# Moving the later half of the FFN down-weight block sums from the GpSimd engine to the Vector engine, inside the GLU value/gate phase

A Trainium2 kernel in raw Bass, reviewed for correctness before it was run.

## The reference

~~~python
import math
import jax, jax.numpy as jnp
from jax import lax
import numpy as np
D_MODEL = 1024
BATCH = 1
SEQ = 1024
DEPTH = 1
SSM_GROUP = 16
SSM_STATE = 64
SSM_WIDTH = D_MODEL // 2
SSM_GROUPS = SSM_WIDTH // SSM_GROUP
HEAD_DIM = 64
ATTN_PATTERNS = ((128, 1), (512, 4), (2048, 16))
N_PATTERNS = len(ATTN_PATTERNS)
HEADS_PER_PATTERN = (D_MODEL // 2) // HEAD_DIM
N_ATTN_HEADS = N_PATTERNS * HEADS_PER_PATTERN
ATTN_WIDTH = N_ATTN_HEADS * HEAD_DIM
ATTN_OUT = HEADS_PER_PATTERN * HEAD_DIM
BLOCK = 128
N_IN = SSM_WIDTH + 3 * ATTN_WIDTH + 2 * D_MODEL
D_FF = 2816
CONV_WIDTH = 3
EPS = 1e-6
kernel_name = "hybrid_s5_dilated_attn_convffn"
def rmsnorm(t, g):
    tf = t.astype(jnp.float32)
    return tf * lax.rsqrt(jnp.mean(tf * tf, axis=-1, keepdims=True) + EPS) * g.astype(jnp.float32)
def alibi_slopes():
    i = np.arange(1, N_ATTN_HEADS + 1, dtype=np.float32)
    s = np.exp2(-8.0 * i / N_ATTN_HEADS).astype(np.float32)
    return jnp.asarray(s.reshape(HEADS_PER_PATTERN, N_PATTERNS).T)
def s5_scan(u, lam_re, lam_im, log_dt, b_re, b_im, c_re, c_im, d_skip):
    bsz, l, _ = u.shape
    u = u.astype(jnp.float32).reshape(bsz, l, SSM_GROUPS, SSM_GROUP)
    dt = jnp.exp(log_dt.astype(jnp.float32))[:, None]
    lr = lam_re.astype(jnp.float32)
    li = lam_im.astype(jnp.float32)
    mag = jnp.exp(lr * dt)
    ar = mag * jnp.cos(li * dt)
    ai = mag * jnp.sin(li * dt)
    den = lr * lr + li * li
    cr = ((ar - 1.0) * lr + ai * li) / den
    ci = (ai * lr - (ar - 1.0) * li) / den
    br = b_re.astype(jnp.float32)
    bi = b_im.astype(jnp.float32)
    bbar_re = cr[..., None] * br - ci[..., None] * bi
    bbar_im = cr[..., None] * bi + ci[..., None] * br
    bu_re = jnp.einsum('blgc,gpc->lbgp', u, bbar_re)
    bu_im = jnp.einsum('blgc,gpc->lbgp', u, bbar_im)
    a_re = jnp.broadcast_to(ar, (l, 1, SSM_GROUPS, SSM_STATE))
    a_im = jnp.broadcast_to(ai, (l, 1, SSM_GROUPS, SSM_STATE))
    def combine(e1, e2):
        a1r, a1i, b1r, b1i = e1
        a2r, a2i, b2r, b2i = e2
        return (a2r * a1r - a2i * a1i,
                a2r * a1i + a2i * a1r,
                a2r * b1r - a2i * b1i + b2r,
                a2r * b1i + a2i * b1r + b2i)
    _, _, x_re, x_im = lax.associative_scan(combine, (a_re, a_im, bu_re, bu_im), axis=0)
    y = (jnp.einsum('gcp,lbgp->blgc', c_re.astype(jnp.float32), x_re)
         - jnp.einsum('gcp,lbgp->blgc', c_im.astype(jnp.float32), x_im))
    return y.reshape(bsz, l, SSM_WIDTH) + d_skip.astype(jnp.float32) * u.reshape(bsz, l, SSM_WIDTH)
def dilated_window_attention(q, k, v, slopes, window, dilation):
    b, l, h, dh = q.shape
    n = l // dilation
    reach = window // dilation
    nb = -(-n // BLOCK)
    n_pad = nb * BLOCK
    def strided(t):
        t = t.reshape(b, n, dilation, h, dh).transpose(0, 2, 1, 3, 4)
        t = jnp.pad(t, ((0, 0), (0, 0), (0, n_pad - n), (0, 0), (0, 0)))
        return t.reshape(b, dilation, nb, BLOCK, h, dh)
    def with_prev(t):
        prev = jnp.pad(t, ((0, 0), (0, 0), (1, 0), (0, 0), (0, 0), (0, 0)))[:, :, :-1]
        return jnp.concatenate([prev, t], axis=3)
    qb = strided(q)
    kc = with_prev(strided(k))
    vc = with_prev(strided(v)).astype(jnp.float32)
    s = jnp.einsum('brnqhd,brnkhd->brnhqk', qb, kc).astype(jnp.float32)
    qi = jnp.arange(BLOCK)[:, None]
    ki = jnp.arange(2 * BLOCK)[None, :]
    delta = qi + BLOCK - ki
    key_idx = jnp.arange(nb)[:, None] * BLOCK - BLOCK + jnp.arange(2 * BLOCK)[None, :]
    valid = ((delta >= 0) & (delta <= reach))[None] & (key_idx >= 0)[:, None, :]
    bias = -slopes.astype(jnp.float32)[:, None, None] * (delta * dilation).astype(jnp.float32)[None]
    s = jnp.where(valid[None, None, :, None], s + bias[None, None, None], -jnp.inf)
    m = jnp.max(s, axis=-1, keepdims=True)
    p = jnp.exp(s - m)
    den = jnp.sum(p, axis=-1, keepdims=True)
    o = jnp.einsum('brnhqk,brnkhd->brnqhd', p, vc) / jnp.swapaxes(den, 3, 4)
    lse = jnp.swapaxes((m + jnp.log(den))[..., 0], 3, 4)
    o = o.reshape(b, dilation, n_pad, h, dh)[:, :, :n].transpose(0, 2, 1, 3, 4).reshape(b, l, h, dh)
    lse = lse.reshape(b, dilation, n_pad, h)[:, :, :n].transpose(0, 2, 1, 3).reshape(b, l, h)
    return o, lse
def causal_dwconv(t, w, bias):
    f = t.shape[-1]
    y = lax.conv_general_dilated(
        t.astype(jnp.float32), w.astype(jnp.float32)[:, None, :],
        window_strides=(1,), padding=[(w.shape[0] - 1, 0)],
        dimension_numbers=('NWC', 'WIO', 'NWC'), feature_group_count=f)
    return y + bias.astype(jnp.float32)
def setup_inputs(seed: int = 0) -> dict:
    key = jax.random.key(seed)
    ks = jax.random.split(key, 24)
    f32 = jnp.float32
    def nrm(k, shape, scale):
        return jax.random.normal(k, shape, f32) * scale
    gp = (DEPTH, SSM_GROUPS, SSM_STATE)
    return {
        'x': nrm(ks[0], (BATCH, SEQ, D_MODEL), 1.0),
        'norm_mix_g': 1.0 + nrm(ks[1], (DEPTH, D_MODEL), 0.02),
        'w_in': nrm(ks[2], (DEPTH, D_MODEL, N_IN), D_MODEL ** -0.5),
        'ssm_lambda_re': -0.5 * jnp.exp(nrm(ks[3], gp, 0.05)),
        'ssm_lambda_im': jnp.broadcast_to(jnp.pi * jnp.arange(SSM_STATE, dtype=f32), gp) + nrm(ks[4], gp, 0.01),
        'ssm_log_dt': jax.random.uniform(ks[5], (DEPTH, SSM_GROUPS), f32, math.log(1e-3), math.log(1e-1)),
        'ssm_b_re': nrm(ks[6], (DEPTH, SSM_GROUPS, SSM_STATE, SSM_GROUP), (2 * SSM_GROUP) ** -0.5),
        'ssm_b_im': nrm(ks[7], (DEPTH, SSM_GROUPS, SSM_STATE, SSM_GROUP), (2 * SSM_GROUP) ** -0.5),
        'ssm_c_re': nrm(ks[8], (DEPTH, SSM_GROUPS, SSM_GROUP, SSM_STATE), SSM_STATE ** -0.5),
        'ssm_c_im': nrm(ks[9], (DEPTH, SSM_GROUPS, SSM_GROUP, SSM_STATE), SSM_STATE ** -0.5),
        'ssm_d': nrm(ks[10], (DEPTH, SSM_WIDTH), 1.0),
        'glu_w_val': nrm(ks[11], (DEPTH, SSM_WIDTH, D_MODEL), SSM_WIDTH ** -0.5),
        'glu_w_gate': nrm(ks[12], (DEPTH, SSM_WIDTH, D_MODEL), SSM_WIDTH ** -0.5),
        'q_norm_g': 1.0 + nrm(ks[13], (DEPTH, HEAD_DIM), 0.02),
        'k_norm_g': 1.0 + nrm(ks[14], (DEPTH, HEAD_DIM), 0.02),
        'w_attn_up': nrm(ks[15], (DEPTH, ATTN_OUT, D_MODEL), ATTN_OUT ** -0.5),
        'w_out': nrm(ks[16], (DEPTH, D_MODEL, D_MODEL), D_MODEL ** -0.5),
        'norm_ffn_g': 1.0 + nrm(ks[17], (DEPTH, D_MODEL), 0.02),
        'ffn_w_gate': nrm(ks[18], (DEPTH, D_MODEL, D_FF), D_MODEL ** -0.5),
        'ffn_w_up': nrm(ks[19], (DEPTH, D_MODEL, D_FF), D_MODEL ** -0.5),
        'ffn_conv_w': nrm(ks[20], (DEPTH, CONV_WIDTH, D_FF), CONV_WIDTH ** -0.5),
        'ffn_conv_b': nrm(ks[21], (DEPTH, D_FF), 0.01),
        'ffn_w_down': nrm(ks[22], (DEPTH, D_FF, D_MODEL), D_FF ** -0.5),
    }
def reference(x, norm_mix_g, w_in, ssm_lambda_re, ssm_lambda_im, ssm_log_dt, ssm_b_re, ssm_b_im,
              ssm_c_re, ssm_c_im, ssm_d, glu_w_val, glu_w_gate, q_norm_g, k_norm_g, w_attn_up,
              w_out, norm_ffn_g, ffn_w_gate, ffn_w_up, ffn_conv_w, ffn_conv_b, ffn_w_down):
    b, l, _ = x.shape
    slopes = alibi_slopes()
    scale = HEAD_DIM ** -0.5
    for i in range(DEPTH):
        hmix = rmsnorm(x, norm_mix_g[i])
        proj = hmix @ w_in[i].astype(jnp.float32)
        o1 = SSM_WIDTH
        o2 = o1 + 3 * ATTN_WIDTH
        u_ssm = proj[..., :o1]
        qkv = proj[..., o1:o2].reshape(b, l, 3, N_PATTERNS, HEADS_PER_PATTERN, HEAD_DIM)
        gate_a = jax.nn.sigmoid(proj[..., o2:o2 + D_MODEL])
        gate_b = jax.nn.sigmoid(proj[..., o2 + D_MODEL:])
        y_ssm = jax.nn.gelu(s5_scan(u_ssm, ssm_lambda_re[i], ssm_lambda_im[i], ssm_log_dt[i],
                                    ssm_b_re[i], ssm_b_im[i], ssm_c_re[i], ssm_c_im[i], ssm_d[i]),
                            approximate=False)
        y_a = (y_ssm @ glu_w_val[i].astype(jnp.float32)) * jax.nn.sigmoid(y_ssm @ glu_w_gate[i].astype(jnp.float32))
        q = rmsnorm(qkv[:, :, 0], q_norm_g[i]) * scale
        k = rmsnorm(qkv[:, :, 1], k_norm_g[i])
        v = qkv[:, :, 2]
        outs = []
        lses = []
        for g, (window, dilation) in enumerate(ATTN_PATTERNS):
            o_g, lse_g = dilated_window_attention(q[:, :, g], k[:, :, g], v[:, :, g], slopes[g], window, dilation)
            outs.append(o_g)
            lses.append(lse_g)
        wgt = jax.nn.softmax(jnp.stack(lses, axis=0), axis=0)
        o_attn = jnp.sum(wgt[..., None] * jnp.stack(outs, axis=0), axis=0).reshape(b, l, ATTN_OUT)
        y_b = o_attn @ w_attn_up[i].astype(jnp.float32)
        mixed = (gate_a * y_a + gate_b * y_b) @ w_out[i].astype(jnp.float32)
        x = (x.astype(jnp.float32) + mixed).astype(x.dtype)
        hf = rmsnorm(x, norm_ffn_g[i])
        g_pre = causal_dwconv(hf @ ffn_w_gate[i].astype(jnp.float32), ffn_conv_w[i], ffn_conv_b[i])
        ff = (jax.nn.gelu(g_pre, approximate=False) * (hf @ ffn_w_up[i].astype(jnp.float32))) @ ffn_w_down[i].astype(jnp.float32)
        x = (x.astype(jnp.float32) + ff).astype(x.dtype)
    return x
_drawn_inputs = setup_inputs
def setup_inputs(seed=0):
    import zlib
    import numpy as np
    out = dict(_drawn_inputs(seed))
    spreads = {}
    factors = {'norm_mix_g': 6.747,
     'ssm_lambda_re': 8.0,
     'ssm_lambda_im': 2.804,
     'ssm_log_dt': 2.904,
     'ssm_b_re': 3.929,
     'ssm_b_im': 3.977,
     'ssm_c_re': 3.93,
     'ssm_c_im': 4.009,
     'q_norm_g': 8.0,
     'k_norm_g': 8.0,
     'norm_ffn_g': 3.701,
     'ffn_conv_b': 8.0}
    for name, (base, spread) in spreads.items():
        noise = np.random.default_rng([zlib.crc32(name.encode()), seed]).standard_normal(out[name].shape)
        drawn = base * np.exp(spread * noise) if base else spread * noise
        out[name] = __import__('jax').numpy.asarray(drawn.astype(out[name].dtype))
    for name, factor in factors.items():
        out[name] = (out[name] * factor).astype(out[name].dtype)
    return out
~~~

## The kernel before

This version passed the check below.

Parts that the change does not touch are left out, as marked.

~~~python
from contextlib import ExitStack
import numpy as np
import concourse.bass as bass
from concourse import mybir
F32 = mybir.dt.float32
F32R = mybir.dt.float32r
ALU = mybir.AluOpType
ACT = mybir.ActivationFunctionType
P = 128
T = 1024
D = 1024
KC = D // P
HT = 512
DH = 64
HEADS = 8
HP = HEADS // 2
DIL = (1, 4, 16)
NPAT = len(DIL)
REACH = 128
NEG = -1e30
EPS = 1e-6
SSM_W = 512
NGROUP = 32
GC = 16
NST = 64
CH = 8
NCH = T // CH
GB = 8
FF = 2816
NF = FF // P
EXP_LN_SET = 6
GELU_SET = 10
NU = NF - 2
SLOTS = 7
I_A11, I_A12, I_S2, I_S1, I_S4, I_S3, I_A22 = range(1, SLOTS + 1)
SUMS = 9
# ... lines 37 to 40 left out
RB, RSTEP = 6, 5
LAG = 3
XR = 3
NWARM = 8
NK = NF // 2
STEPS = 7 * NK
RING = 4
# ... lines 48 to 65 left out
def bass_hybrid_block(nc, xT, wblocks, wup, masks, consts, gmix, gffn, gqk, lam, bmat, cmat, dsk, cw, smallc, out):
    ctx = ExitStack()
    with ctx:
        def sem(name):
            return ctx.enter_context(nc.semaphore(name))
        def tensors(stack):
            return lambda name, shape, dt=F32: stack.enter_context(nc.sbuf_tensor(name, shape, dt))
        u_scr = nc.dram_tensor("u_scr", [SSM_W, T], F32).ap()
        y_scr = nc.dram_tensor("y_scr", [SSM_W, T], F32).ap()
        o_scr = nc.dram_tensor("o_scr", [HP, P, T], F32).ap()
        zb_scr = nc.dram_tensor("zb_scr", [KC, P, T], F32).ap()
        x1_scr = nc.dram_tensor("x1_scr", [KC, P, T], F32).ap()
        ff_scr = nc.dram_tensor("ff_scr", [NF, P, T], F32).ap()
        wsum_scr = nc.dram_tensor("wsum_scr", [2, NK, P, T], F32).ap()
        stat_scr = nc.dram_tensor("stat_scr", [2, 2, T], F32).ap()
        wgt_scr = nc.dram_tensor("wgt_scr", [2, 2, T], F32).ap()
        rt_scr = nc.dram_tensor("rt_scr", [NGROUP, NST, 2, NCH + 1], F32).ap()
# ... lines 83 to 98 left out
        with ExitStack() as s:
            sb = tensors(s)
            a12 = sb("a12", [P, 4, HT])
        sb = tensors(ctx)
        gbuf = sb("gbuf", [P, 2, T + 2])
# ... lines 104 to 192 left out
        with ExitStack() as s:
# ... lines 194 to 199 left out
            sb("over_zb", [P, T])
            ws = [sb("ws0", [P, 2, T])]
            sg2 = sb("sg2", [P, 2, HT])
            t2 = sb("t2", [P, 2, HT])
            ws.append(sb("ws1", [P, 2, T]))
        with ExitStack() as s:
            sb = tensors(s)
# ... lines 207 to 249 left out
        LAST = 3 * HP - 1
        bank = [ctx.enter_context(nc.psum_tensor(f"bank{i}", [P, HT], F32)) for i in range(8)]
# ... lines 252 to 295 left out
        ff_in, ff_in0 = o_in + y_in + mask_in, [16] * (HP - 1) + [32] * HP + [16 * HP] * NPAT
        ws_in, ws_done, ws_out = [sem(f"ws_in{i}") for i in range(2)], sem("ws_done"), [sem(f"ws_out{i}") for i in range(2)]
        dw_in, x1r_in = x_in[0:RING], x_in[RING:KC]
        dw_hi, dw_lo, da_hi, da_lo, da_sum, da_sum5, da_sum4 = (
# ... lines 300 to 318 left out
        def down_weight(t):
            q, c = divmod(t, NK)
            if q in (M_1, M_2, M_4):
                rows = wblocks[116 + c + (NK if q != M_1 else 0)]
            else:
                rows = wsum_scr[0 if q in (M_6, M_7) else 1, c]
            return half(rows, 1 if q in (M_4, M_7, M_5) else 0)
        def b_part(c, k, h):
            return half(ff[:, c + NK * k, :], h)
        def down_act(t):
            q, c = divmod(t, NK)
            return b_part(c, *{M_1: (0, 0), M_2: (1, 0), M_6: (0, 0), M_7: (0, 1), M_5: (0, 1), M_4: (1, 0), M_3: (1, 1)}[q])
        def x1_part(d, m, h):
# ... lines 332 to 367 left out
        def _(sp_):
# ... lines 369 to 501 left out
            def load_rows(c):
                if c >= 2:
                    sp_.wait_ge(ws_out[c % 2], 32 * (c // 2))
                for k in range(2):
                    sp_.dma_start(ws[c % 2][:, k, :], wblocks[116 + NK * k + c]).then_inc(ws_in[c % 2], 16)
            def store_sums(c):
                sp_.wait_ge(ws_done, c + 1)
                for k in range(2):
                    sp_.dma_start(wsum_scr[k, c], ws[c % 2][:, k, :]).then_inc(ws_out[c % 2], 16)
            sp_.wait_ge(state_done, HP)
            sp_.wait_ge(osplit, HP)
# ... lines 513 to 520 left out
            for m in range(KC):
                sp_.wait_ge(z_done, 2 * m + 2)
                sp_.dma_start(zb2[:], zb_scr[m]).then_inc(zb_in, 16)
                load(B_VG + m + 2, wblocks[58 + m], m % 2)
                if KC - 1 + m < NK:
                    load_rows(KC - 1 + m)
                if KC - 2 + m < NK:
                    store_sums(KC - 2 + m)
            def save_x1(m):
# ... lines 530 to 563 left out
            for i in range(2):
                sp_.wait_ge(ws_out[i], 32 * ((NK + 1 - i) // 2))
            load_pair(0, 0)
            sp_.wait_ge(lo_done, B_G + 4)
# ... lines 568 to 615 left out
            sp_.wait_ge(prod, SLOTS * NU)
            store_ff(NK - 1, 1)
            for p in range(2):
                sp_.wait_ge(ff_out[p], 16 * NK)
            extra = {}
            for g, h, rows, t0, per in ((4, 0, range(15, 22), 8, 2), (5, 1, range(11, 15), 12, 2), (6, 1, (4, 15, 5, 16), 15, 2),
# ... lines 622 to 633 left out
            for m in range(4):
                store_out(4 + 2 * m, 1, 1, s17[:, m, :])
                store_out(5 + 2 * m, 0, 1, a12[:, m, :])
            for m in range(4):
                store_out(12 + m, 1, 0, osb[:, 4 + m, :])
            sp_.wait_ge(out_done, 16 * 16)
        @block.gpsimd
        def _(pool):
            chain = Chain(pool, pool_c)
            def lo(n, par, cols=1024):
                pool.wait_ge(hi_done, n + 1)
                pool.tensor_tensor(wlo[par][:, 0:cols], raw[par][:, 0:cols], whi[par][:, 0:cols].bitcast(F32),
                                   ALU.subtract).then_inc(lo_done, 1)
            link, tt = chain.link, pool.tensor_tensor
            def cmul(dr, di, ar, ai, br, bi, tmp):
                link(tt(dr, ar, br, ALU.mult))
                link(tt(tmp, ai, bi, ALU.mult))
                link(tt(dr, dr, tmp, ALU.subtract))
                link(tt(di, ai, br, ALU.mult))
                link(tt(tmp, ar, bi, ALU.mult))
# ... lines 654 to 671 left out
            def ssm_ratio():
# ... lines 673 to 680 left out
                link(tt(pr[:, 9], pr[:, 9], li, ALU.mult))
                link(tt(pr[:, 11], pr[:, 11], pr[:, 9], ALU.subtract))
                link(tt(pr[:, 11], pr[:, 11], pr[:, 3], ALU.mult))
            def ssm_coefficients():
# ... lines 685 to 747 left out
                qk_scale(0, 0, 0, 0)
                qk_scale(0, 0, 0, 1)
                pool.wait_ge(small_in, 16)
                chain.link(pool.tensor_scalar(cci[:], cci[:], sgn, None, ALU.mult))
                pool.tensor_scalar(g_a[:].rearrange("p g n -> p n g"), er[:], gns, None, ALU.mult)
                qk_scale(0, 0, 0, 2)
                qk_scale(0, 0, 0, 3)
                ssm_signs()
            def rescale(a, ag, hp, h):
                nm = natural(num[:, :], ag, h)
                if ag == 1:
                    pool.wait_ge(d_read, 2 * a + 1)
                else:
                    pool.wait_ge(merged, 2 * merge_no(hp, ag) + 2)
                pool.wait_ge(ab_in, 32 * (merge_no(hp, ag) + 1))
                chain.link(pool.tensor_tensor(nm, nm, natural(ab[:, 0, :], ag, h), ALU.mult))
            def weigh(a, ag, hp, h):
                nm = natural(num[:, :], ag, h)
                pool.wait_ge(d_read, 2 * a + h + 2)
                pool.tensor_tensor(nm, nm, split2(t_num[:, h, :], ag), ALU.add).then_inc(merged, 1)
            def slot(n, g, b, a, ag, hp):
                par0 = {0: 0, 1: 1, 2: 0}.get(g)
                for j in range(12):
                    if n is not None and j % 4 == 0:
                        k = j // 4 + 1
                        lo(b + k, (par0 + k) % 2)
                    if n is not None and j in (4, 6, 8, 10):
                        qk_scale(n, g, b, (j - 4) // 2)
                    if a and ag != 1 and j in (4, 6):
                        pg, ph, h = (ag + 2) % 3, hp - (ag == 0), j // 2 - 2
                        rescale(a - 1, pg, ph, h)
                        weigh(a - 1, pg, ph, h)
                    if a and ag == 0 and j == 7:
                        pool.wait_ge(merged, 4 * hp + 2)
                        pool.dma_start(o_scr[hp - 1], num[:]).then_inc(pool_dma, 16)
                    if g == 2 and j == 11 and hp < HP - 1:
                        lo(b + 4, 0)
                    if ag == 0 and j == 11 and hp < HP - 1:
                        seeds(hp)
                        rotations(1, 16)
                    if n is None and j == 0:
                        lo(B_E1, 0)
                        pool.wait_ge(prep_b, 2)
                        tb_table(0)
                    if n is None and j == 4:
                        lo(B_E1 + 1, 1)
                        g_table(0)
                if n is None:
                    pool.wait_ge(wgt_done, 2 * HP)
                    gp_table(0)
                    for h in range(2):
                        rescale(a, ag, hp, h)
                        weigh(a, ag, hp, h)
            pool.sem_inc(merged, 2)
            stage_a(pool, first, slot, ublock)
            def e1(it, last=False):
                b = B_E1 + 4 * it
                lo(b + 1, 1, HT)
                lo(b + 2, 0)
                if not last:
                    pool.wait_ge(kt_done, it + 1)
                    tb_table(it + 1)
                lo(b + 3, 1, HT)
                lo(b + 4, 0)
                if not last:
                    pool.wait_ge(y_done, 2 * it + 2)
                    g_table(it + 1)
                    gp_table(it + 1)
            lo(B_E1 + 2, 0, HT)
            lo(B_E1 + 3, 1, HT)
            pool.wait_ge(kt_done, 1)
            tb_table(1)
            lo(B_E1 + 4, 0)
            pool.wait_ge(y_done, 2)
            g_table(1)
            gp_table(1)
            with pool.Fori(1, 3) as it:
                chain.enter(it - 1, 9)
                e1(it)
            chain.leave(2)
            e1(3, last=True)
            pool.sem_inc(z_done, 2)
            def weight_sums(c):
                pool.wait_ge(ws_in[c % 2], 32 * (c // 2 + 1))
                a11, a21, a12, a22 = (half(ws[c % 2][:, k, :], d) for k in range(2) for d in range(2))
                link(tt(a22, a21, a22, ALU.add))
                link(tt(a21, a11, a21, ALU.subtract))
                link(tt(a11, a22, a11, ALU.subtract))
                tt(a12, a12, a11, ALU.subtract).then_inc(ws_done, 1)
            for m in range(KC):
                lo(B_E2 + m + 1, (m + 1) % 2)
                if m > 1:
                    weight_sums(m - 2)
            for m in range(KC):
                lo(B_VG + m + 1, (m + 1) % 2)
                if KC - 2 + m < NK:
                    weight_sums(KC - 2 + m)
                pool.wait_ge(zb_in, 16 * (m + 1))
                for h in range(2):
                    z = half(zt[:, m, :], h)
                    pool.wait_ge(sga_done, 2 * m + h + 1)
                    pool.wait_ge(t2_done, 2 * m + h + 3)
                    chain.link(pool.tensor_tensor(t2[:, h, :], t2[:, h, :], z, ALU.mult))
                    pool.tensor_tensor(z, t2[:, h, :], half(zb2[:], h), ALU.add).then_inc(z_done, 1)
            def add_squares(k, p):
                pool.wait_ge(xsq_done, KC + 2 * k + 2)
                pool.wait_ge(acc_done, k)
                pool.tensor_tensor(ssq[:], ssq[:], sqb1[:, p, :], ALU.add).then_inc(acc_done, 1)
            pool.sem_inc(acc_done, 1)
            lo(B_F + 1, 1)
            lo(B_F + 2, 0)
            with pool.Fori(1, KC // 2) as m2:
                lo(B_F + 2 * m2 + 1, 1)
                add_squares(2 * m2 - 1, 1)
                lo(B_F + 2 * m2 + 2, 0)
                add_squares(2 * m2, 0)
            lo(B_G + 1, 1)
            lo(B_G + 2, 0)
            lo(B_G + 3, 1)
            def rest(i, u, u_par):
                pool.wait_ge(hi_p, SLOTS * u + i)
                pool.tensor_tensor(piece[i][1], weights(u_par)[i], piece[i][0].bitcast(F32), ALU.subtract).then_inc(lo_p, 1)
            for i in range(1, SLOTS + 1):
                rest(i, 0, 0)
            for i in range(1, SLOTS + 1):
                rest(i, 1, 1)
            with pool.Fori(1, NU // 2) as i2:
                for p in range(2):
                    for i in range(1, SLOTS + 1):
                        rest(i, 2 * i2 + p, p)
            for t in range(STEPS):
                pool.wait_ge(dw_hi, t + 1)
                pool.tensor_tensor(dwlo[:, t % RING, :], dw_raw[:, t % RING, :], dwhi[:, t % RING, :].bitcast(F32),
                                   ALU.subtract).then_inc(dw_lo, 1)
        @block.tensor
        def _(pe):
            def mm3(ps, par, w0, k_list, hi, lo_, h, start, stop):
                for k in k_list:
                    c = w0(k)
                    a, b, x, y = whi[par][:, c:c + P], wlo[par][:, c:c + P], half(hi[:, k, :], h), half(lo_[:, k, :], h)
                    nc.tensor.matmul(ps, a, x, start=start and k == k_list[0], stop=False)
                    nc.tensor.matmul(ps, a, y, start=False, stop=False)
                    last = nc.tensor.matmul(ps, b, x, start=False, stop=stop and k == k_list[-1])
                return last
            def cols(k):
                return k * P
            def ready(n):
                pe.wait_ge(lo_done, n + 1)
            def sum_squares(n, gi):
                pe.wait_ge(sql_done, 4 * n + gi + 1)
                nc.tensor.matmul(b_nb[:], ones_r[:], sqh[:, gi % 2, :], start=True, stop=False)
                nc.tensor.matmul(b_nb[:], ones_r[:], sql[:], start=False, stop=True).then_inc(ss_done, 1)
            def first():
                pe.wait_ge(cst_in, 16)
                for i in range(NWARM):
                    nc.tensor.matmul(b_o[1][:, 0:2 * P], ident, cst_s[:, 1:3], start=True, stop=True)
                for k in range(KC + LAG):
                    if k < KC:
                        if k == 0:
                            ready(0)
                        pe.wait_ge(h_lo, k + 1)
                        for h in range(2):
                            last = mm3(b_proj[h][:], 0, cols, [k], hhi, hlo, h, k == 0, k == KC - 1)
                            if k == KC - 1:
                                last.then_inc(groups, 1)
                    c = k - LAG
                    if c == 0:
                        ready(1)
                    if c >= 0:
                        for h in range(2):
                            last = mm3(b_s[h][:], 1, cols, [c], hhi, hlo, h, c == 0, c == KC - 1)
                            if c == KC - 1:
                                last.then_inc(groups, 1)
                    if k == KC - 1:
                        pe.wait_ge(xadd_done, KC - 1)
                        for h, bk in enumerate((b_t, b_nb)):
                            nc.tensor.matmul(bk[:], ones, half(utmp[:].rearrange("p j k -> p (j k)"), h),
                                             start=True, stop=True).then_inc(ssx_done, 1)
                ready(2)
                for i in range(4):
                    h, part = i // 2, i % 2
                    last = mm3(b_o[h][:], 0, cols, range(4 * part, 4 * part + 4), hhi, hlo, h, part == 0, part == 1)
                    if part:
                        last.then_inc(groups, 1)
                    if i:
                        pe.wait_ge(ln_done, i)
                    sum_squares(0, i)
            def ublock(hp, n):
                ready(n)
                for h in range(2):
                    pe.wait_ge(pev, 2 * n + h - 1)
                    mm3(b_proj[h][:], 1, cols, range(KC), hhi, hlo, h, True, True).then_inc(groups, 1)
# ... lines 940 to 1248 left out
            def down_tile_mm(t, m):
                q, c = divmod(t, NK)
                r, ps = slice(m * P, (m + 1) * P), dbank(q, m)
                if c == 0:
# ... lines 1253 to 1255 left out
                nc.tensor.matmul(ps, a, y, start=False, stop=False)
                last = nc.tensor.matmul(ps, b, x, start=False, stop=c == NK - 1)
                if c == NK - 1 and m < 3:
                    last.then_inc(down_tile, 1)
                return last
# ... lines 1261 to 1275 left out
        def _(act):
# ... lines 1277 to 1485 left out
            def down_act_hi(t):
                q, c = divmod(t, NK)
                arrival = {(M_1, 0): (0, 4), (M_1, 4): (1, 4), (M_1, 8): (2, 3), (M_2, 0): (3, 4), (M_2, 4): (4, 7)}.get((q, c))
                if arrival:
# ... lines 1490 to 1495 left out
            def snap(m):
                act.wait_ge(*((down_tile, m + 1) if m < 3 else (down_used, NK)))
                act.activation(s17[:, m, :], dbank(M_1, m), ACT.Copy).then_inc(down_snap, 1)
            def unit(i2, p, first=False, last=False):
# ... lines 1500 to 1565 left out
            for t in range(RING, STEPS):
                down_act_hi(t)
                down_weight_hi(t)
                if 0 <= t - RING - NK < 4:
                    snap(t - RING - NK)
        @block.vector
        def _(dve):
            V = nc.vector
            chain = Chain(dve, dve_c)
            link = chain.link
            TT = V.tensor_tensor
# ... lines 1577 to 1615 left out
            for k in range(KC):
                dve.wait_ge(hhi_done, k + 1)
                V.scalar_tensor_tensor(hlo[:, k, :], x0[:, k, :], gm[:, k:k + 1], hhi[:, k, :].bitcast(F32),
                                       ALU.mult, ALU.subtract).then_inc(h_lo, 1)
                if k == 0:
                    hi(1, 1)
# ... lines 1622 to 1638 left out
            def merge_max(a, ag, hp):
# ... lines 1640 to 1643 left out
                rn_, nn, up = by_token(run[:, 0], ag), in_chunk(new[:, 0], ag), by_token(wgt[:, 1], ag)
                link(TT(up, rn_, nn, ALU.subtract))
                link(TT(rn_, rn_, nn, ALU.min))
                down, up = wgt[0:2 * KC, 0], wgt[0:2 * KC, 1]
# ... lines 1648 to 1687 left out
            def square_lo(n, gi):
                dve.wait_ge(sq_done, 4 * n + gi + 1)
                if n or gi:
                    dve.wait_ge(ss_done, 4 * n + gi)
                TT(sql[:], sq[:, gi % 2, :], sqh[:, gi % 2, :].bitcast(F32), ALU.subtract).then_inc(sql_done, 1)
            def first():
                dve.wait_ge(cst_in, 16)
# ... lines 1695 to 1708 left out
            def slot(n, g, b, a, ag, hp):
# ... lines 1710 to 1752 left out
                        hi(B_E1 + 1, 1, need=2 * B_E1)
                    if g == 2 and j == 11 and hp < HP - 1:
                        hi(b + 4, 0, need=2 * (b + 3))
                    if n is None and j == 11:
                        merge_max(a, ag, hp)
                        merge_sum(a, ag, hp)
                    if n is None and j >= 10:
                        gate_in(0, 0, j - 10)
                if n is None:
                    for q in range(HP - 1):
                        if q == 2:
                            gate_in(0, 1, 0, bank[3])
                            hi(B_E1 + 2, 0, HT, need=2 * (B_E1 + 1))
                            for h in range(2):
                                merge_psum(a, ag, hp, h)
                            gate_in(0, 1, 1)
                        dve.wait_ge(o_in[q], 16)
                        link(V.tensor_copy(ohi[:, q, :], o_st[:, q % 2, :]))
                        TT(olo[:, q, :], o_st[:, q % 2, :], ohi[:, q, :].bitcast(F32), ALU.subtract).then_inc(osplit, 1)
            stage_a(dve, first, slot, ublock)
            dve.wait_ge(merged, 4 * HP + 2)
            V.memset(mm_[:], 0.0).then_inc(mm_zero, 1)
            link(V.tensor_copy(ohi[:, HP - 1, :], num[:]))
            TT(olo[:, HP - 1, :], num[:], ohi[:, HP - 1, :].bitcast(F32), ALU.subtract).then_inc(osplit, 1)
            link(V.memset(zz[:, :, 0], 0.0))
            def gated(it, p, block):
                for h in range(2):
                    m = 2 * it + p
                    dve.wait_ge(sg_done, 2 * m + h + 3)
                    dve.wait_ge(groups, 2 * block + h + 1)
                    TT(half(zb[p][:], h), bank[2 + h][:], half(zb[p][:], h), ALU.mult).then_inc(zb_done, 1)
            def rotate(it, subs=range(2)):
                dve.wait_ge(rt_in, 32 * (it + 1))
                for sub in subs:
                    dve.wait_ge(v_done, 2 * it + sub + 1)
                    r = slice(4 * sub, 4 * sub + 4)
                    v0, v1 = (bank[4 + 2 * sub + i][:].rearrange("p (g k) -> p g k", k=NCH) for i in range(2))
                    TT(ww[:, r], v0, rt[:, r, 0, 1:], ALU.mult)
                    link(TT(wt[:, r], v1, rt[:, r, 1, 1:], ALU.mult))
                    link(TT(ww[:, r], ww[:, r], wt[:, r], ALU.add))
            def scan(it):
                for gl in range(GB):
                    d = mag8[:].rearrange("p (b g) -> p b g", g=GB)[:, it][:, gl:gl + 1]
                    last = V.tensor_tensor_scan(zz[:, gl, 1:], d.broadcast_to([P, NCH - 1]), ww[:, gl, 0:NCH - 1], 0.0, ALU.mult, ALU.add)
                link(last)
                TT(ww[:], zz[:], rt[:, :, 0, 0:NCH], ALU.mult)
                TT(wt[:], zz[:], rt[:, :, 1, 0:NCH], ALU.mult).then_inc(state_done, 1)
            def y_du(q):
                dve.wait_ge(y_in[q], 32)
                V.scalar_tensor_tensor(yraw[:, q, :], uraw[:, q, :], dsk_s[:, q:q + 1], yraw[:, q, :], ALU.mult, ALU.add).then_inc(ydu, 1)
            def y_lo(q):
                dve.wait_ge(ysplit_hi, q + 1)
                TT(ylo[:, q, :], gt[:, q % 2, :], yhi[:, q, :].bitcast(F32), ALU.subtract).then_inc(ysplit, 1)
            def e1(it):
                b = B_E1 + 4 * it
                hi(b + 1, 1, HT, need=2 * b)
                gate_in(it, 0, 0)
                hi(b + 2, 0, need=2 * (b + 1))
                gate_in(it, 0, 1)
                rotate(it)
                gated(it, 0, b + 1)
                scan(it)
                hi(b + 3, 1, HT, need=2 * (b + 2))
                gate_in(it, 1, 0)
                hi(b + 4, 0, need=2 * (b + 3))
                gate_in(it, 1, 1)
                gated(it, 1, b + 3)
            hi(B_E1 + 3, 1, HT, need=2 * (B_E1 + 2))
            rotate(0, [0])
            gated(0, 0, B_E1 + 2)
            rotate(0, [1])
            hi(B_E1 + 4, 0, need=2 * (B_E1 + 3))
            scan(0)
            gated(0, 1, B_E1 + 3)
            with dve.Fori(1, 3) as it:
                chain.enter(it - 1, 5)
                e1(it)
            chain.leave(2)
            e1(3)
            def z_lo(k):
                dve.wait_ge(zs_hi, k + 1)
                TT(hlo[:, k, :], zt[:, k, :], hhi[:, k, :].bitcast(F32), ALU.subtract).then_inc(zs_lo, 1)
            def gate_a_in(m, h):
                dve.wait_ge(groups, G_E2 + 2 * m + h + 1)
                TT(half(zt[:, m, :], h), bank[h][:], half(rs0[:], h), ALU.mult).then_inc(gpre, 1)
            for m in range(KC):
                hi(B_E2 + m + 1, (m + 1) % 2, need=G_E2 + 2 * m)
                gate_a_in(m, 0)
                gate_a_in(m, 1)
                if m == 0:
                    for q in range(HP):
                        y_du(q)
                if m in (1, 2):
                    y_lo(2 * m - 2)
                    y_lo(2 * m - 1)
            for m in range(KC):
                hi(B_VG + m + 1, (m + 1) % 2, need=G_VG + 4 * m)
                if m:
                    z_lo(m - 1)
                for h in range(2):
                    dve.wait_ge(sgt_done, 2 * m + h + 1)
                    dve.wait_ge(z_done, 2 * m + h + 1)
                    TT(t2[:, h, :], bank[2 + h][:], sg2[:, h, :], ALU.mult).then_inc(t2_done, 1)
            z_lo(KC - 1)
            dve.wait_ge(ws_out[0], 32 * ((NK + 1) // 2))
            for m in range(KC):
                if m < KC - 1:
                    hi(B_F + m + 1, (m + 1) % 2, need=G_F + 2 * m)
                else:
                    hi(B_G, 0, need=G_F + 2 * m)
                dve.wait_ge(xr_in[m % 2], 16 * (m // 2 + 1))
                if m >= XR:
                    dve.wait_ge(x1_out, 16 * (m - XR + 1))
                    dve.wait_ge(xsq_done, KC + 2 * (m - XR) + 2)
                for h in range(2):
                    dve.wait_ge(groups, G_F + 2 * m + h + 1)
                    TT(half(x1[:, m % XR, :], h), bank[2 * (m % 2) + h][:], half(xin[:, m % 2, :], h), ALU.add).then_inc(x1_done, 1)
                if m == KC - 1:
                    hi(B_G + 1, 1, need=G_G)
                dve.wait_ge(hhi_done, KC + m + 1)
                V.scalar_tensor_tensor(quarter_of(m, 1), x1[:, m % XR, :].rearrange("p (h t) -> p h t", h=2), gf[:, m:m + 1],
                                       quarter_of(m, 0).bitcast(F32), ALU.mult, ALU.subtract).then_inc(h_lo, 1)
            link(V.memset(gbuf[:, :, 0:2], 0.0))
            def t_adds(c):
                dve.wait_ge(tsc_done, c + 1)
                b11, b12, b21, b22 = (tbuf[c % 2][:, i, h * HT:(h + 1) * HT] for i in range(2) for h in range(2))
                link(TT(b22, b22, b12, ALU.subtract))
                link(TT(b12, b12, b11, ALU.subtract))
                link(TT(b11, b11, b22, ALU.add))
                TT(b21, b21, b11, ALU.subtract).then_inc(tadd_done, 1)
            def t_lo(c):
                dve.wait_ge(thi_done, c + 1)
                for i in range(2):
                    last = TT(tlo[:, 2 * i:2 * i + 2, c, :], tbuf[c % 2][:, i, :].rearrange("p (h t) -> p h t", h=2),
                              thi[:, 2 * i:2 * i + 2, c, :].bitcast(F32), ALU.subtract)
                last.then_inc(tlo_done, 1)
            def s_adds(i2, p, first=False):
                u, w = 2 * i2 + p, weights(p)
                dve.wait_ge(pair_in[1 - p], 32 * (i2 + 1))
                if first:
                    dve.wait_ge(x1_out, 16 * KC)
                    dve.wait_ge(acc_done, KC - 1)
                else:
                    dve.wait_ge(lo_p, SLOTS * u - SLOTS + I_S3)
                TT(st[:, S_1], w["A21"], w[I_A22], ALU.add).then_inc(s_added, 1)
                TT(st[:, S_3], w[I_A11], w["A21"], ALU.subtract).then_inc(s_added, 1)
                dve.wait_ge(s_added, 4 * u + 1)
                TT(st[:, S_2], st[:, S_1], w[I_A11], ALU.subtract).then_inc(s_added, 1)
                dve.wait_ge(s_added, 4 * u + 3)
                TT(st[:, S_4], w[I_A12], st[:, S_2], ALU.subtract).then_inc(s_added, 1)
            def conv(f2, p):
                w = conv_w(f2, p)
                dve.wait_ge(tap_done, 2 * f2 + p + 1)
                link(V.scalar_tensor_tensor(cv[:], gbuf[:, p, 1:T + 1], w[:, 1:2], cv[:], ALU.mult, ALU.add))
                V.scalar_tensor_tensor(cv[:], gbuf[:, p, 0:T], w[:, 0:1], cv[:], ALU.mult, ALU.add).then_inc(cv_done, 1)
            def activated(f2, p):
                dve.wait_ge(gelu_done, 2 * f2 + p + 1)
                if not isinstance(f2, int) or f2:
                    dve.wait_ge(ff_out[p], 16 * f2)
            def gate_evict(p):
                gr = G_G + 4 * p
                for h in range(2):
                    dve.wait_ge(groups, gr + h + 1)
                    last = TT(gbuf[:, p, 2 + h * HT:2 + (h + 1) * HT], fbank(p, 0, h), half(rs1[:], h), ALU.mult)
                last.then_inc(gs_done, 1)
            def up_evict(p):
                activated(0, p)
                for h in range(2):
                    dve.wait_ge(groups, G_G + 4 * p + 2 + h + 1)
                    TT(half(ffo[p][:], h), half(cv[:], h), fbank(p, 1, h), ALU.mult).then_inc(ff_done, 1)
            def finish_unit(i2, p):
                u = 2 * i2 + p
                dve.wait_ge(prod, SLOTS * u + I_A22)
                dve.wait_ge(cdone, SUMS * u + N_C22)
                TT(pbank(I_A22), up_t[:, 0], pbank(I_A22), ALU.add).then_inc(cdone, 1)
                activated(i2 + 1, p)
                TT(half(ffo[p][:], 1), half(cv[:], 1), pbank(I_S1), ALU.mult).then_inc(ff_done, 1)
                dve.wait_ge(cdone, SUMS * u + N_C21)
                TT(half(ffo[p][:], 0), half(cv[:], 0), pbank(I_A22), ALU.mult).then_inc(ff_done, 1)
            def unit(i2, p, first=False, last=False):
                u = 2 * i2 + p
                def added(n):
                    dve.wait_ge(cdone, SUMS * u + n)
                g = [gbuf[:, p, 2 + h * HT:2 + (h + 1) * HT] for h in range(2)]
                if first:
                    up_evict(1)
                else:
                    finish_unit(i2 + p - 1, 1 - p)
                if not last:
                    s_adds(i2 + p, 1 - p)
                dve.wait_ge(prod, SLOTS * u + I_A12)
                dve.wait_ge(copied, u + 1)
                TT(pbank(I_A12), s1_t[:], pbank(I_A12), ALU.add).then_inc(cdone, 1)
                dve.wait_ge(prod, SLOTS * u + I_S2)
                if not first:
# ... lines 1948 to 1971 left out
            def down_act_lo(t):
                dve.wait_ge(da_hi, t + 1)
                TT(dalo[:, t % RING, :], down_act(t), dahi[:, t % RING, :].bitcast(F32), ALU.subtract).then_inc(da_lo, 1)
            def quarters(c):
                return [b_part(c, k, h) for k in range(2) for h in range(2)]
            def sums_3_2(c):
# ... lines 1978 to 1980 left out
                b11, b12, b21, b22 = quarters(c)
                link(TT(b12, b22, b12, ALU.subtract))
                TT(b11, b11, b12, ALU.add).then_inc(da_sum, 1)
            def sum_4(c):
                b11, b12, b21, b22 = quarters(c)
                dve.wait_ge(da_sum, c + 1)
                TT(b21, b21, b11, ALU.subtract).then_inc(da_sum4, 1)
            def sum_1(c):
                b11, b12, b21, b22 = quarters(c)
                dve.wait_ge(da_lo, NK * M_7 + c + 1)
                TT(b12, b22, b11, ALU.subtract).then_inc(da_sum5, 1)
            def product_in(q, m):
                dve.wait_ge(*((down_tile, 3 * q + m + 1) if m < 3 else (down_used, NK * (q + 1))))
            def tile_11(m):
                product_in(M_2, m)
# ... lines 1996 to 2002 left out
            def partial_3(m):
                product_in(M_3, m)
                TT(a12[:, m, :], s17[:, m, :], dbank(M_3, m), ALU.add).then_inc(down_read, 1)
            def partial_6(m):
                product_in(M_6, m)
                dve.wait_ge(down_read, 4 + m + 1)
                link(TT(a12[:, m, :], a12[:, m, :], dbank(M_6, m), ALU.add))
                TT(s_2[:, m, :], s17[:, m, :], dbank(M_6, m), ALU.add).then_inc(down_read, 1)
            def partial_7(m):
# ... lines 2012 to 2020 left out
            def tiles_22_12(m):
# ... lines 2022 to 2025 left out
                TT(s17[:, m, :], s17[:, m, :], osb[:, m, :], ALU.add).then_inc(out_ready, 1)
                TT(a12[:, m, :], a12[:, m, :], osb[:, m, :], ALU.add).then_inc(out_ready, 1)
            def tile_21(m):
                product_in(M_4, m)
# ... lines 2030 to 2058 left out
            at = {}
            for c in range(NK):
                at.setdefault(16 + 2 * c, []).append((sums_3_2, c))
                at.setdefault(37 + c, []).append((sum_4, c))
                at.setdefault(48 + c, []).append((sum_1, c))
            for m in range(4):
                at.setdefault((25, 29, 33, 35)[m], []).append((tile_11, m))
                at.setdefault(37 + m, []).append((partial_3, m))
                at.setdefault(47 + m, []).append((partial_6, m))
                at.setdefault(51 + 2 * m, []).append((scaled, a12, a12, 0, 1, m))
                at.setdefault(59 + m, []).append((partial_7, m))
                at.setdefault(63 + m, []).append((scaled, s17, s_2, 1, 1, m))
# ... lines 2071 to 2095 left out
def kernel(**inputs):
# ... lines 2097 to 2130 left out
    arrays = {
# ... lines 2132 to 2138 left out
        "gqk": np.stack([np.tile(a[x][0], 2) for x in ("q_norm_g", "k_norm_g")], axis=1),
# ... lines 2140 to 2149 left out
    for name, v in arrays.items():
        v = np.ascontiguousarray(v)
        feed[f"in_{name}"] = v
        aps.append(nc.dram_tensor(f"in_{name}", v.shape, F32, kind="ExternalInput").ap())
    aps.append(nc.dram_tensor("out_t", (KC, P, T), F32, kind="ExternalOutput").ap())
# ... lines 2155 to 2158 left out
~~~

## The change

The change relieves GpSimd during the value/gate loop, where it already makes the low weight parts and the gated sums. The combinations of down-projection rows for `c` = 6 to 10 are now computed by the Vector engine, with the same four in-place operations and the same `ws_in`, `ws_done` and `ws_out` handshake. GpSimd keeps `c` = 0 to 5 in the preceding E2 loop, and the loads and stores on the sync queue stay as they were.

~~~diff
--- before.py
+++ after.py
@@ -839,10 +839,8 @@
                 if m > 1:
                     weight_sums(m - 2)
             for m in range(KC):
                 lo(B_VG + m + 1, (m + 1) % 2)
-                if KC - 2 + m < NK:
-                    weight_sums(KC - 2 + m)
                 pool.wait_ge(zb_in, 16 * (m + 1))
                 for h in range(2):
                     z = half(zt[:, m, :], h)
                     pool.wait_ge(sga_done, 2 * m + h + 1)
@@ -1844,12 +1842,21 @@
                         y_du(q)
                 if m in (1, 2):
                     y_lo(2 * m - 2)
                     y_lo(2 * m - 1)
+            def weight_sums(c):
+                dve.wait_ge(ws_in[c % 2], 32 * (c // 2 + 1))
+                a11, a21, a12, a22 = (half(ws[c % 2][:, k, :], d) for k in range(2) for d in range(2))
+                link(TT(a22, a21, a22, ALU.add))
+                link(TT(a21, a11, a21, ALU.subtract))
+                link(TT(a11, a22, a11, ALU.subtract))
+                TT(a12, a12, a11, ALU.subtract).then_inc(ws_done, 1)
             for m in range(KC):
                 hi(B_VG + m + 1, (m + 1) % 2, need=G_VG + 4 * m)
                 if m:
                     z_lo(m - 1)
+                if KC - 2 + m < NK:
+                    weight_sums(KC - 2 + m)
                 for h in range(2):
                     dve.wait_ge(sgt_done, 2 * m + h + 1)
                     dve.wait_ge(z_done, 2 * m + h + 1)
                     TT(t2[:, h, :], bank[2 + h][:], sg2[:, h, :], ALU.mult).then_inc(t2_done, 1)
~~~

## The check

The check is the build for the chip, then a run in the instruction-level simulator with its race detector on. The run must end, and the outputs must be finite and agree with the reference within bounds. The ways it can end:

A. it passes
B. a data race: two accesses to the same memory (SBUF, PSUM or DRAM) that nothing orders, a PSUM bank conflict among them
C. a semaphore race: a wait that different increments can meet, or an increment or clear that is not ordered with a wait and can change what the wait sees
D. deadlock or hang: instructions wait on each other for ever, whether the build finds the cycle, the simulator stops, or the run times out
E. NaN or inf turns up in an output or on the way
F. wrong values: finite, but they differ from the reference by more than the check allows
G. a read of memory that was never written or still holds another tile's data, or an access out of bounds
H. the build refuses the kernel: no space, an operand or instruction that the hardware rules do not allow, or a check of the builder such as low-precision accumulation
I. the chip stops the program with an error

## The review, before the run

**Coverage.** GpSimd's E2 loop calls `weight_sums(m - 2)` for m = 2..7, which gives c = 0..5. The Vector loop calls `weight_sums(KC - 2 + m)` while it is below NK = 11, which gives c = 6..10. That is eleven calls and eleven `ws_done` increments, as before. The final `ws_out` waits, 192 and 160, still add up.

**`ws_done`, the least trusted place.** It used to have one producer, so `sp_.wait_ge(ws_done, c + 1)` meant that sums 0..c were finished. It now has two producers: GpSimd makes increments 1..6 and Vector makes 7..11. The count names a particular sum only if Vector's first increment cannot come before GpSimd's sixth, or before the wait for 6.

- Vector's `weight_sums(6)` waits for `ws_in[0]` ≥ 32·(3+1) = 128, the arrival of `load_rows(6)`.
- `load_rows(6)` waits for `ws_out[0]` ≥ 96, the stores of c = 0, 2 and 4. This needs `ws_done` ≥ 5 and says nothing of c = 5, which lives in `ws[1]`.
- The visible sync loop issues `load_rows(KC - 1 + m)` before `store_sums(KC - 2 + m)`. The preceding loop is not shown. Continued backwards, it issues `load_rows(6)` and then `store_sums(5)`, so the load does not follow the wait for `ws_done` ≥ 6.
- Vector's other waits before this point are `gate_a_in(7, h)` and `hi(B_VG + 1, 1, need=G_VG)`. They need the PE to finish block B_E2+7, hence `lo(B_E2 + 7)`, which GpSimd runs at m = 6. GpSimd runs `weight_sums(4)`, `lo(B_VG)` and `weight_sums(5)` after that.
- The `z_done` wait stands after the new call, and at m = 0 there is no `z_lo`.

So nothing orders Vector's increment for c = 6 after GpSimd's for c = 5, or after the sync engine's wait for 6. Five GpSimd increments plus Vector's first make 6. `store_sums(5)` could then send `ws[1]` to `wsum_scr` while GpSimd is still rewriting it.

In likely timing GpSimd wins. Vector must first see a whole PE block finish, while GpSimd has one 1024-column and four 512-column operations left. The values would probably be right, but the ordering is not guaranteed. A race detector should object to the semaphore before any wrong byte appears. If it instead drops the edge from the ambiguous wait, it would report a data race on `ws[1]`.

From the wait for 7 onward all six GpSimd increments are required, and later increments come from Vector in order. Only the handover is exposed.

**`ws` buffers.** For c = 6 the chain is GpSimd sum 4, store 4, `ws_out[0]`, load 6, `ws_in[0]`, Vector. It is closed, since Vector cannot supply the increment that releases store 4. `ws[1]` at c = 7 goes through store 5 and `ws_out[1]` ≥ 96, so it inherits the doubt above.

**Deadlock.** Vector m = 1 needs load 7, issued at sync m = 0 under `z_done` ≥ 2, which the initial `pool.sem_inc(z_done, 2)` meets. Vector m = 2 needs load 8 under `z_done` ≥ 4, which needs `t2` of m = 0, already past. Vector m calls `hi` before its sum, so GpSimd's `lo(B_VG + m + 1)` is not held by it. No cycle was found.

**Same-engine hazards.** The first three operations go through `link`, covering the read of `a22` and `a11` after their writes and the overwrite of `a21`. The fourth increments `ws_done`. The Vector chain grows by 15 links after `chain.leave(2)`. Later counts come from the chain object, and no visible wait fixes its value.

**Operands and numerics.** All operands are fp32 in SBUF, 512 columns, starting at partition 0, and there is no PSUM use. The local `a12` shadows the outer tensor only within the function. The arithmetic is unchanged.

Chances: A 10%, B 9%, C 76%, D 2%, E 0.5%, F 1%, G 0.5%, H 0.5%, I 0.5%.

Forecast: C

## The result

The version failed with a semaphore race.

~~~text
SemaphoreRace: DVE (I-13341) increments semaphore 238:ws_done from 6 to 7 and is not ordered after SP (I-583)'s wait for it >= 6, which can be met by Pool (I-1970) (incremented it to 6) and also by this update: on hardware the wait may pass after either.
~~~

## The repair

A later version passed the same check. Against the failing version:

~~~diff
--- before.py
+++ after.py
@@ -288,19 +288,19 @@
         cv_done, gelu_done, ff_done = (sem(x) for x in ("cv_done", "gelu_done", "ff_done"))
         gs_done, tap_done = sem("gs_done"), sem("tap_done")
         tsc_done, tadd_done, thi_done, tlo_done = (sem(x) for x in ("tsc_done", "tadd_done", "thi_done", "tlo_done"))
         t_in = [sem(f"t_in{i}") for i in range(2)]
         pair_in = [sem(f"pair_in{i}") for i in range(2)]
         hi_p, lo_p, prod = sem("hi_p"), sem("lo_p"), sem("prod")
         copied, cdone, s_added = sem("copied"), sem("cdone"), sem("s_added")
         ff_out = [sem(f"ff_out{i}") for i in range(2)]
         ff_in, ff_in0 = o_in + y_in + mask_in, [16] * (HP - 1) + [32] * HP + [16 * HP] * NPAT
-        ws_in, ws_done, ws_out = [sem(f"ws_in{i}") for i in range(2)], sem("ws_done"), [sem(f"ws_out{i}") for i in range(2)]
+        ws_in, ws_done, ws_done2, ws_out = [sem(f"ws_in{i}") for i in range(2)], sem("ws_done"), sem("ws_done2"), [sem(f"ws_out{i}") for i in range(2)]
         dw_in, x1r_in = x_in[0:RING], x_in[RING:KC]
         dw_hi, dw_lo, da_hi, da_lo, da_sum, da_sum5, da_sum4 = (
             sem(x) for x in ("dw_hi", "dw_lo", "da_hi", "da_lo", "da_sum", "da_sum5", "da_sum4"))
         down_used, down_tile, down_snap, down_read = (sem(x) for x in ("down_used", "down_tile", "down_snap", "down_read"))
         acc_done = sem("acc_done")
         out_ready, out_done = sem("out_ready"), sem("out_done")
         def fbank(p, w, h):
             return bank[4 * (1 - p) + 2 * w + h][:]
         def quarter_of(k, part):
@@ -499,19 +499,19 @@
             with sp_.Fori(1, 3) as it:
                 e1(it)
             e1(3, last=True)
             def load_rows(c):
                 if c >= 2:
                     sp_.wait_ge(ws_out[c % 2], 32 * (c // 2))
                 for k in range(2):
                     sp_.dma_start(ws[c % 2][:, k, :], wblocks[116 + NK * k + c]).then_inc(ws_in[c % 2], 16)
             def store_sums(c):
-                sp_.wait_ge(ws_done, c + 1)
+                sp_.wait_ge(*((ws_done, c + 1) if c < KC - 2 else (ws_done2, c - KC + 3)))
                 for k in range(2):
                     sp_.dma_start(wsum_scr[k, c], ws[c % 2][:, k, :]).then_inc(ws_out[c % 2], 16)
             sp_.wait_ge(state_done, HP)
             sp_.wait_ge(osplit, HP)
             for m in range(KC):
                 load(B_E2 + m + 2, wblocks[50 + m], m % 2)
                 if m:
                     load_rows(m - 1)
                 if m > 1:
@@ -1843,19 +1843,19 @@
                 if m in (1, 2):
                     y_lo(2 * m - 2)
                     y_lo(2 * m - 1)
             def weight_sums(c):
                 dve.wait_ge(ws_in[c % 2], 32 * (c // 2 + 1))
                 a11, a21, a12, a22 = (half(ws[c % 2][:, k, :], d) for k in range(2) for d in range(2))
                 link(TT(a22, a21, a22, ALU.add))
                 link(TT(a21, a11, a21, ALU.subtract))
                 link(TT(a11, a22, a11, ALU.subtract))
-                TT(a12, a12, a11, ALU.subtract).then_inc(ws_done, 1)
+                TT(a12, a12, a11, ALU.subtract).then_inc(ws_done2, 1)
             for m in range(KC):
                 hi(B_VG + m + 1, (m + 1) % 2, need=G_VG + 4 * m)
                 if m:
                     z_lo(m - 1)
                 if KC - 2 + m < NK:
                     weight_sums(KC - 2 + m)
                 for h in range(2):
                     dve.wait_ge(sgt_done, 2 * m + h + 1)
                     dve.wait_ge(z_done, 2 * m + h + 1)
~~~

## Which parts matter

Each of these was run through the same check:

- only the part of the repair at lines 297 to 297 (from `ws_in, ws_done, ws_out = [sem(f"ws_in{i}") for i in range(2)], sem("ws`) of the failing version: failed with a semaphore race, as before
- the repair without its part at lines 508 to 508 (from `sp_.wait_ge(ws_done, c + 1)`) of the failing version: deadlocked ("DeadlockException: Deadlock detected! / simulate(): machine quiescent with 6 timeline(s) still parked — deadlock: /   core 0 I-10895: parked on SemWait { wait: SyncWait { sync_type: semaphore, id: 202, ant_name: Some("z_done"), wait_mode: sem_ge_imm, wait_value: Some(6), wait_reg: None }, receive_overhead_ns: 8 }")
- the repair without its part at lines 1852 to 1852 (from `TT(a12, a12, a11, ALU.subtract).then_inc(ws_done, 1)`) of the failing version: failed with a semaphore race, as before

## Why

**Cause.** `ws_done` gained a second producer. GpSimd still increments it in the E2 loop: `weight_sums(m - 2)` for m = 2..7 gives c = 0..5, so increments 1 to 6. The new Vector function ends with `TT(a12, a12, a11, ALU.subtract).then_inc(ws_done, 1)` and runs for c = 6..10, giving increments 7 to 11. The sync engine's `sp_.wait_ge(ws_done, c + 1)` was not changed. For c = 5 it waits for 6, and that is safe only if Vector's first increment cannot arrive before GpSimd's sixth.

**Nothing gives that order.**

- Vector's sum for c = 6 waits for `ws_in[0]` ≥ 32·(3+1) = 128, which `load_rows(6)` supplies.
- `load_rows(6)` waits for `ws_out[0]` ≥ 96, the stores of c = 0, 2 and 4. This needs `ws_done` ≥ 5 and says nothing about c = 5.
- In the sync engine's E2 loop, printed with the repair, `load_rows(m - 1)` precedes the `if m > 1:` branch. At m = 7 this issues `load_rows(6)`. The body of that branch is cut off. If it is `store_sums(m - 2)`, the wait for 6 belongs to the same trip and follows that load.
- Vector's wait on the matrix engine can be traced, as far as the code is printed, to GpSimd's low weight part for block `B_E2 + 7`. GpSimd makes that part at m = 6, before the sum for c = 5.

So the count 6 may be six GpSimd increments, or five GpSimd increments and one from Vector.

**The message.** In the simulated run GpSimd came first: "Pool (I-1970) (incremented it to 6)". Vector then took it from 6 to 7. The checker objects because this update "is not ordered after" the sync engine's wait for ≥ 6 and could also have met it.

**The repair.** Vector increments a new semaphore `ws_done2`. `store_sums` waits on `ws_done` for c < KC − 2 = 6, and otherwise on `ws_done2` for c − KC + 3 = c − 5. That asks for 1 to 5 when c = 6 to 10, which matches Vector's five increments. Each semaphore now has one producer that works in order, so a value names a particular sum. This is a cure: `ws[1]` cannot be stored before GpSimd has finished c = 5.

**The runs of parts.**

- The declaration alone (line 297) changes nothing: the same race. It only supplies the name.
- Without line 1852 Vector still increments `ws_done`, so the race stays. By the arithmetic `ws_done2` would also never rise, but the race was reported first.
- Without line 508 the run deadlocks. In code order, the sync engine's first value/gate trip loads `zb2`, then reaches `store_sums(6)`, which waits for `ws_done` ≥ 7. Only GpSimd's six increments remain, so it stops there. The `zb2` load of the second trip lies behind that wait, so GpSimd's second trip stays at `pool.wait_ge(zb_in, 16 * (m + 1))` with 32 wanted. `z_done` stays at 2 + 2 = 4, and the reported waiter wants 6.

Lines 508 and 1852 are therefore both needed, and 297 serves them. The rest of the printed repair is unchanged context.

**Not settled.** The message does not name the engine parked on `z_done` ≥ 6. The printed waits for that value on the sync and Vector engines stand behind earlier blocked waits, so the waiter is probably in lines left out. Whether the bad order ever occurs in time was not run.

## On a chip

It could do harm: if Vector's increment overtook GpSimd's sixth, the sync engine could store `ws[1]`, and then reload it, while GpSimd was still rewriting it, which could give wrong down-projection sums with no error. This rests on the code, on the tool's "on hardware the wait may pass after either", and on the Trainium skill's "Trainium Architecture — The Big Picture", by which engines run in parallel and synchronize only through semaphores. Nothing was run on a chip, and the simulated order was the harmless one.

## The review in hindsight

The review forecast C, and the result agrees in letter, semaphore and value. The deciding step was asking what orders the first increment of the new producer after the last of the old one: "nothing orders Vector's increment for c = 6 after GpSimd's for c = 5, or after the sync engine's wait for 6".

It reached this by following Vector's waits backwards with numbers: `ws_in[0]` ≥ 128, then `ws_out[0]` ≥ 96, which covers stores 0, 2 and 4 but not 5. The order inside the sync engine's E2 loop was then left out, and the review marked its reading as continued backwards from the visible loop. The lines printed with the repair put the `load_rows` call ahead of the `if m > 1:` branch, as it supposed.

It also separated likely timing ("In likely timing GpSimd wins") from guaranteed order. The message bears this out, since GpSimd did make the sixth increment in the run. No real flaw was found.

## What to carry to other kernels

When part of a loop's work moves to another engine, check every counting semaphore that the work increments: with two producers, a total by itself no longer says whose work is done. It is not enough that the number of increments still matches the waits; check what keeps the new producer's first increment from standing in for an old producer's increment that some wait counts on. A prefetch distance of two buffers can leave exactly one such wait uncovered. Give each producer its own semaphore and change the wait and the increment together: here, changing one without the other left the race or caused a deadlock.
